# A change to a kernel

A Trainium2 kernel in Tile. Each change is traced through the code before it is run; then its result is given, and at the end why.

## The inputs

From the reference program:

~~~python
D_MODEL = 1024
BATCH = 1
SEQ = 256
DEPTH = 2
D_FF = 2816
NORM_EPS = 1e-6
NSA_HEADS = 8
NSA_KV_HEADS = 2
NSA_GROUP = NSA_HEADS // NSA_KV_HEADS
NSA_HEAD_DIM = 64
CMP_BLOCK = 32
CMP_STRIDE = 16
SEL_BLOCK = 64
SEL_TOPK = 16
WINDOW = 512
Q_BLOCK = 128
ROPE_THETA = 10000.0
FORCE_SCORE = 1e4
SSD_HEADS = 16
SSD_HEAD_DIM = 64
SSD_D_INNER = SSD_HEADS * SSD_HEAD_DIM
SSD_GROUPS = 2
SSD_STATE = 128
SSD_CONV = 4
SSD_CHUNK = 128
SSD_NORM_EPS = 1e-5
RWKV_HEAD_DIM = 64
RWKV_HEADS = D_MODEL // RWKV_HEAD_DIM
DECAY_LORA = 64
AAA_LORA = 64
GATE_LORA = 160
RWKV_GN_EPS = 64e-5
N_EVEN = (DEPTH + 1) // 2
N_ODD = DEPTH // 2
NSA_Q_W = NSA_HEADS * NSA_HEAD_DIM
NSA_KV_W = NSA_KV_HEADS * NSA_HEAD_DIM
SSD_XBC = SSD_D_INNER + 2 * SSD_GROUPS * SSD_STATE
IN_SPLITS = (NSA_Q_W, NSA_KV_W, NSA_KV_W, NSA_KV_W, NSA_KV_W, NSA_KV_W, NSA_KV_W,
             NSA_HEADS * 3, SSD_D_INNER, SSD_XBC, SSD_HEADS)
IN_WIDTH = sum(IN_SPLITS)
MIX_OUT_WIDTH = NSA_Q_W + SSD_D_INNER
def setup_inputs(seed=0):
    out = dict(first_inputs(seed))
    for name, value in second_inputs(seed + 1).items():
        if name != "x":
            out[name + "_2"] = value
    return out
def setup_inputs(seed=0):
    import zlib
    import numpy as np
    out = dict(_drawn_inputs(seed))
    spreads = {}
    factors = {'a_cmp_pe_k': 8.0,
     'a_cmp_pe_v': 8.0,
     'c_w1': 8.0,
     'c_w2': 8.0,
     'c_ln_b': 3.984,
     'norm_g_2': 6.185,
     'lam_q2_2': 8.0,
     'subln_g_2': 8.0,
     'final_g_2': 2.672}
    for name, (base, spread) in spreads.items():
        noise = np.random.default_rng([zlib.crc32(name.encode()), seed]).standard_normal(out[name].shape)
        drawn = base * np.exp(spread * noise) if base else spread * noise
        out[name] = __import__('jax').numpy.asarray(drawn.astype(out[name].dtype))
    for name, factor in factors.items():
        out[name] = (out[name] * factor).astype(out[name].dtype)
    return out
~~~

## The kernel

This version passes the check below. Parts that the changes do not touch are left out, as marked.

~~~python
import itertools
import math
from contextlib import ExitStack
import numpy as np
import concourse.bass as bass
import concourse.tile as tile
from concourse import mybir
F32 = mybir.dt.float32
FR = mybir.dt.float32r
BF = mybir.dt.bfloat16
I32 = mybir.dt.int32
AF = mybir.ActivationFunctionType
OP = mybir.AluOpType
AX = mybir.AxisListType.X
PSUM = bass.MemoryType.PSUM
T = 256
D = 1024
TM = T + 16
F = 2816
KT = D // 128
FT = F // 128
EPS = 1e-6
def _tables():
# ... lines 24 to 33 left out
    for t in range(2):
        c[f"rope{t}"] = np.concatenate([co[t] / 8, si[t] / 8, co[t], si[t]], 1)
# ... lines 36 to 54 left out
    ang2 = (np.arange(TM, dtype=f)[None, :] * inv2[:, None]).astype(f).astype(np.float64)
# ... lines 56 to 70 left out
SHARED = {"qr0", "qr1", "kr0", "kr1", "ropeA", "ropeB", "P", "PT", "R", "E", "yt", "xds", "xd", "state", "ecs", "sq", "zs", "vbd", "yh", "yl"}
UW, NRAW, NHL = 1024, 3, 4
# ... lines 73 to 76 left out
class Net:
# ... lines 78 to 130 left out
    def psum(self, tag="at", bufs=4):
        return self.ps.tile([128, 512], F32, name=self.nm(tag), tag=tag, bufs=bufs)
# ... lines 133 to 136 left out
    def weight(self, src, kt, cols, srcs=None, gain=None):
# ... lines 138 to 140 left out
        for dst, s in srcs(r) if srcs else [(r, src)]:
            nc.sync.dma_start(dst, s)
# ... lines 143 to 145 left out
    def split(self, r, kt, cols, gain=None):
        nc = self.nc
        hi = self.slot("whi", FR, NHL, self.nloc[1])
        lo = self.slot("wlo", FR, NHL, self.nloc[1])
        self.unit += 1
        h = hi[:, : kt * cols].rearrange("p (k c) -> p k c", k=kt)
        l = lo[:, : kt * cols].rearrange("p (k c) -> p k c", k=kt)
        if gain is None:
            nc.scalar.activation(h, r, AF.Copy)
            nc.vector.tensor_tensor(l, r, h, OP.subtract)
        else:
            nc.scalar.activation(h, r, AF.Copy, scale=gain)
            nc.vector.scalar_tensor_tensor(l, r, gain, h, op0=OP.mult, op1=OP.subtract)
        return h, l
    def mm3(self, out, xh, xl, wh, wl, start, stop, w_stationary=False):
        mm = self.nc.tensor.matmul
# ... lines 162 to 170 left out
        V_ = self.nc.vector
# ... lines 172 to 179 left out
        V_.scalar_tensor_tensor(p, p, 2.961082696914673, y, op0=OP.add, op1=OP.mult)
        V_.scalar_tensor_tensor(y, q, 0.9603146314620972, p, op0=OP.add, op1=OP.mult)
        return y
    def rsqrt(self, v, n, tag="rs"):
# ... lines 184 to 232 left out
    def xT(self, t, layer, i, norm=False):
# ... lines 234 to 238 left out
        def evac(k, p):
            g = self.gain(layer, i, k)
            nc.scalar.activation(self.xh[:, k, c], p, AF.Copy, scale=g)
            nc.vector.scalar_tensor_tensor(self.xl[:, k, c], p, g, self.xh[:, k, c], op0=OP.mult, op1=OP.subtract)
# ... lines 243 to 267 left out
    def ffn(self, layer, which, nxt, mid=None):
# ... lines 269 to 273 left out
        with tc.tile_pool(name=self.nm("ffn"), bufs=1) as fp:
# ... lines 275 to 277 left out
            for c in range(6):
# ... lines 279 to 307 left out
                for t in range(2):
# ... lines 309 to 317 left out
                    nc.vector.tensor_tensor(htl[c][:, :, tk], pv, hth[c][:, :, tk], OP.subtract)
# ... lines 319 to 390 left out
    def rope_tok(self, pool, out, src, t, off, dims):
        nc = self.nc
        tab = self.c(f"rope{t}")
# ... lines 394 to 400 left out
        A = pool.tile([128, 512], F32, name=self.nm("ropeA"), tag="t2k", bufs=N2K)
# ... lines 402 to 404 left out
        Av = A[:, :tot * 64].rearrange(f"p ({nd} e) -> p {nd} e", e=64, **kw)
# ... lines 406 to 408 left out
        cb = cb.to_broadcast([128, *dims, 32])
        sb = sb.to_broadcast([128, *dims, 32])
# ... lines 411 to 415 left out
        nc.vector.tensor_tensor(out[..., 0:32], Av[..., 0:32], Bv[..., 0:32], OP.subtract)
# ... lines 417 to 419 left out
    def mixer0(self, nxt):
        nc, a, tc = self.nc, self.a, self.tc
        mm = nc.tensor.matmul
# ... lines 423 to 426 left out
        def tile_(shape, tag, dt=F32, bufs=1):
            if tag in SHARED:
                tag, bufs = "t2k", N2K
            return mp.tile(shape, dt, name=self.nm(tag), tag=tag, bufs=bufs)
# ... lines 431 to 459 left out
        qT = tile_([128, 4, T], "qT")
        kbd = tile_([128, 2, 2, T], "kbd")
        nc.gpsimd.memset(kbd, 0.0)
# ... lines 463 to 475 left out
        for t in range(2):
# ... lines 477 to 479 left out
            self.keys(p, kbd, 0, t)
# ... lines 481 to 489 left out
        for t in range(2):
# ... lines 491 to 494 left out
            nc.vector.tensor_copy(qT[:, :, tk], p.rearrange("p (j c) -> p j c", j=4))
# ... lines 496 to 500 left out
        for t in range(2):
            p = self.tr_psum()
            nc.tensor.transpose(p[:, 256:384], kr[t][:, 2].rearrange("p v e -> p (v e)"), self.ident)
            self.keys(p, kbd, 1, t)
# ... lines 505 to 517 left out
        def attention():
            prep = self.ssd_decays(mp, dtr, pb[:, 1, :], S)
            for _ in self.nsa(mp, kcb, vbd, qT, kbd, V, gates, oTh, oTl, S):
# ... lines 521 to 528 left out
        for ct in range(8, 12, 2):
# ... lines 530 to 540 left out
        one = self.c("le")[:, 127:128]
# ... lines 542 to 544 left out
        def gated(t):
# ... lines 546 to 558 left out
            rs = self.rsqrt(v, 2, "gn")
            rb = self.tr_psum()
            for g in range(2):
                dg = tile_([128, 128], "dg", bufs=2)
                nc.vector.tensor_scalar(dg, self.ident, rs[:, g:g + 1], None, op0=OP.mult)
                mm(rb[:, g * 128:(g + 1) * 128], ones, dg, start=True, stop=True)
            for g in range(2):
                y = xc[:, g * 4:g * 4 + 4, tk]
                nc.vector.tensor_tensor(y, y, rb[:, None, g * 128:(g + 1) * 128].to_broadcast([128, 4, 128]), OP.mult)
                h, l = tile_([128, 4, 128], "yh", FR), tile_([128, 4, 128], "yl", FR)
                nc.scalar.activation(h, y, AF.Copy)
                nc.vector.tensor_tensor(l, y, h, OP.subtract)
# ... lines 571 to 594 left out
    def keys(self, p, kbd, i, t):
        for v in range(2):
            r = slice(v * 64, (v + 1) * 64)
            self.nc.scalar.copy(kbd[r, i, v, t * 128:(t + 1) * 128], p[r, 128 * (i + 1):128 * (i + 2)])
    def compress(self, mp, lhs, w2):
        nc, a = self.nc, self.a
        mm = nc.tensor.matmul
        def tile_(shape, tag, dt=F32, bufs=1):
            return mp.tile(shape, dt, name=self.nm(tag), tag=tag, bufs=bufs)
# ... lines 604 to 606 left out
        for i, n in enumerate("kv"):
# ... lines 608 to 623 left out
            else:
# ... lines 625 to 628 left out
                nc.vector.tensor_tensor(vbd, p[:, None, 256:320].to_broadcast([128, 8, 64]), self.c("vmask")[:, :, None].to_broadcast([128, 8, 64]), OP.mult)
        return kcb, vbd
    def nsa(self, mp, kcb, vbd, qT, kbd, V, gates, oTh, oTl, S):
        nc, a, tc = self.nc, self.a, self.tc
        mm = nc.tensor.matmul
        def tile_(shape, tag, dt=F32, bufs=1):
            if tag in SHARED:
                tag, bufs = "t2k", N2K
            return mp.tile(shape, dt, name=self.nm(tag), tag=tag, bufs=bufs)
# ... lines 638 to 644 left out
        for t in range(2):
            for j in range(4):
                mm(scp[:, t * 128 + j * 32:t * 128 + (j + 1) * 32], qT[:, j, t * 128:(t + 1) * 128], kcb, start=True, stop=True)
        pcT = []
        for t in range(2):
            s = tile_([128, 8, 16], "pc", bufs=2)
            cn = self.c(f"cneg{t}")[:, None, :].to_broadcast([128, 8, 16])
            ck = self.c(f"cok{t}")[:, None, :].to_broadcast([128, 8, 16])
            nc.vector.tensor_tensor(s, scp[:, t * 128:(t + 1) * 128].rearrange("p (h c) -> p h c", h=8), cn, OP.add)
            m = self.small(8, "cm")
            nc.vector.tensor_reduce(m, s, AX, OP.max)
            nc.vector.tensor_tensor(s, s, m[:, :, None].to_broadcast([128, 8, 16]), OP.subtract)
            nc.scalar.activation(s, s, AF.Exp)
            nc.vector.tensor_tensor(s, s, ck, OP.mult)
            nc.vector.tensor_reduce(m, s, AX, OP.add)
# ... lines 660 to 662 left out
            nc.vector.tensor_tensor(s, s, m[:, :, None].to_broadcast([128, 8, 16]), OP.mult)
# ... lines 664 to 669 left out
        for t in range(2):
# ... lines 671 to 673 left out
            for br in range(2):
                P = []
# ... lines 676 to 679 left out
                for u in range(8 // hpb):
                    bank = self.psum()
                    bv = bank.rearrange("p (h k) -> p h k", h=hpb)
                    mm(bv, idr, negr[:, None, 256 - W:256].to_broadcast([128, hpb, W]), start=True, stop=False)
                    for jj in range(hpb // 2):
                        j = u * (hpb // 2) + jj
                        mm(bv[:, 2 * jj:2 * jj + 2, :], qT[:, j, tk], kbd[:, br, :, 0:W], start=False, stop=jj == hpb // 2 - 1)
                    hs = slice(u * hpb, (u + 1) * hpb)
                    nc.vector.tensor_reduce(mx[:, hs], bv, AX, OP.max)
                    nc.vector.tensor_scalar(mx[:, hs], mx[:, hs], -1.0, None, op0=OP.mult)
                    pt = tile_([128, hpb, W], "P", bufs=5)
# ... lines 691 to 702 left out
                    P.append(pt)
                    S["last"] = pt[:, hpb - 1, 0:1]
                    yield
                for kb in range(nk):
                    PT = []
                    for v in range(2):
                        p = self.tr_psum()
                        for j in range(4):
                            pt = P[(2 * j) // hpb]
# ... lines 712 to 724 left out
            nc.vector.tensor_tensor(oTl[:, :, tk], ov, oTh[:, :, tk], OP.subtract)
# ... lines 726 to 746 left out
    def ssd_decays(self, mp, dtr, a_log, S):
        nc = self.nc
        mm = nc.tensor.matmul
        def tile_(shape, tag, dt=F32, bufs=1):
            if tag in SHARED:
                tag, bufs = "t2k", N2K
            return mp.tile(shape, dt, name=self.nm(tag), tag=tag, bufs=bufs)
# ... lines 754 to 759 left out
        nc.vector.scalar_tensor_tensor(dA, dtv, -1.0, ndt[:, None, :].to_broadcast([128, 2, 16]), op0=OP.mult, op1=OP.mult)
        gt, le = self.c("gt"), self.c("le")
        S["ds"] = tile_([128, 16], "ds")
        yield
        for c in range(2):
            for q in range(4):
                h0 = q * 4
                R = tile_([128, 4, 128], "R", bufs=2)
                nc.vector.tensor_tensor(R, dA[:, c, h0:h0 + 4, None].to_broadcast([128, 4, 128]), le[:, None, :].to_broadcast([128, 4, 128]), OP.mult)
# ... lines 769 to 772 left out
                if c == 0:
                    nc.vector.tensor_copy(S["ds"][:, h0:h0 + 4], E[:, :, 127])
                yield
        for g in range(2):
            S["ecs", g] = ecs = tile_([128, 4, 128], "ecs")
            bank = self.psum()
            for i in range(4):
                hp = g * 4 + i
                dbl = tile_([128, 2, 64], "dbl", bufs=2)
                nc.vector.tensor_copy(dbl, dA[:, 1, 2 * hp:2 * hp + 2, None].to_broadcast([128, 2, 64]))
# ... lines 783 to 785 left out
    def ssd(self, mp, xc, dsk, S, c):
        nc = self.nc
        mm = nc.tensor.matmul
        def tile_(shape, tag, dt=F32, bufs=1):
            if tag in SHARED:
                tag, bufs = "t2k", N2K
            return mp.tile(shape, dt, name=self.nm(tag), tag=tag, bufs=bufs)
# ... lines 793 to 798 left out
        nc.vector.tensor_tensor(cbm, p[:, 0:256].rearrange("p (g l) -> p g l", g=2), le[:, None, :].to_broadcast([128, 2, 128]), OP.mult)
        xd = []
        for g in range(2):
# ... lines 802 to 805 left out
            nc.vector.tensor_tensor(xd[g], p.rearrange("p (h e) -> p h e", h=8), S["dt"][:, c, g * 8:(g + 1) * 8, None].to_broadcast([128, 8, 64]), OP.mult)
# ... lines 807 to 813 left out
        for g in range(2):
            yd = self.psum()
            for q in range(2):
                E = S["E", c, g * 2 + q]
                nc.vector.tensor_tensor(E, E, cbm[:, g:g + 1, :].to_broadcast([128, 4, 128]), OP.mult)
# ... lines 819 to 835 left out
            if c == 0:
                xs = tile_([128, 8, 64], "xds")
                nc.vector.tensor_tensor(xs, xd[g], S["ds"][:, g * 8:(g + 1) * 8, None].to_broadcast([128, 8, 64]), OP.mult)
# ... lines 839 to 860 left out
    def m1_low(self, k0, k1):
        V_, n = self.nc.vector, k1 - k0
        r, m = (self.wp.tile([128, UW], F32, name=self.nm("lraw"), tag="raw", bufs=NRAW)[:, 0:n * 288].rearrange("p (k c) -> p k c", k=n) for _ in range(2))
        for c0, c1, i, w in ((0, 64, 1, "c_w1"), (64, 128, 4, "c_a1"), (128, 288, 5, "c_g1")):
            self.nc.sync.dma_start(r[:, :, c0:c1], self.a[w][0].rearrange("(k p) c -> p k c", p=128)[:, k0:k1, :])
            V_.tensor_tensor(m[:, :, c0:c1], r[:, :, c0:c1], self.par[:, i * 8 + k0:i * 8 + k1, None].to_broadcast([128, n, c1 - c0]), OP.mult)
        V_.tensor_tensor(r, r, m, OP.subtract)
# ... lines 868 to 877 left out
    def mixer1(self, nxt):
        nc, a, tc = self.nc, self.a, self.tc
        mm = nc.tensor.matmul
        V_, S_ = nc.vector, nc.scalar
# ... lines 882 to 884 left out
        def tile_(shape, tag, dt=F32, bufs=1):
            return mp.tile(shape, dt, name=self.nm(tag), tag=tag, bufs=bufs)
# ... lines 887 to 905 left out
        V_.tensor_copy(blk.rearrange("p (h e) -> p h e", h=2), hsel[:, :, None].to_broadcast([128, 2, 64]))
# ... lines 907 to 915 left out
        for t in range(2):
            if t:
                hi, lo = (s4([128, KT, 129], n, FR) for n in ("hi", "lo"))
            else:
                hi, lo = hl[0][:, 0], hl[0][:, 1]
            for k0 in (0, 4):
                ks = slice(k0, k0 + 4)
                src = hp[:, ks, t * 128:t * 128 + 129]
                S_.activation(hi[:, ks], src, AF.Copy)
                V_.tensor_tensor(lo[:, ks], src, hi[:, ks], OP.subtract)
            bank = self.psum_p()
            for k in range(KT):
                for i in range(2):
                    c = slice(1 - i, 129 - i)
                    self.mm3(bank[:, 0:288], hi[:, k, c], lo[:, k, c], lw[k][i][0], lw[k][i][1], k + i == 0, k == KT - 1 and i == 1)
# ... lines 931 to 936 left out
        for ks in (slice(0, 4), slice(4, 8)):
            V_.tensor_tensor(xx[:, ks, :], hp[:, ks, 0:256], hp[:, ks, 1:257], OP.subtract)
# ... lines 939 to 945 left out
        def mix(i):
            out = []
            def steps():
                for q in range(2):
                    hi, lo = s4([128, 4, T], "mh", FR), s4([128, 4, T], "ml", FR)
                    out.append((hi, lo))
                    for c in range(2):
# ... lines 953 to 957 left out
                        S_.activation(hi[:, cs], f, AF.Copy)
                        V_.tensor_tensor(lo[:, cs], f, hi[:, cs], OP.subtract)
# ... lines 960 to 974 left out
        at = [s4([128, 4, T], "at") for _ in range(2)]
# ... lines 976 to 1014 left out
        def selection():
            x = s2([8, 512], "sel")
            V_.tensor_copy(x.rearrange("p (h e) -> p h e", h=8), self.ident[0:8, 0:8, None].to_broadcast([8, 8, 64]))
            return x
        def padded(src):
            out = []
            for pr in range(2):
                rs = slice(pr * 64, pr * 64 + 64)
                out.append(s4([128, 4, T], "pad"))
                nc.gpsimd.memset(out[pr][64 - pr * 64:128 - pr * 64], 0.0)
                S_.copy(out[pr][rs], src[rs])
# ... lines 1026 to 1030 left out
        def keys(hf):
# ... lines 1032 to 1055 left out
            for t in range(2):
                tk = slice(t * 128, (t + 1) * 128)
                for pr in range(2):
                    bank = self.psum()
                    for c in range(4):
                        mm(bank[:, c * 128:(c + 1) * 128], at[hf][:, c, tk], Ap[hf][pr][:, c, tk], start=True, stop=True)
                    bv = bank.rearrange("p (c t) -> p c t", c=4)
                    u0 = hf * 8 + pr * 4
# ... lines 1064 to 1077 left out
        def inverses():
# ... lines 1079 to 1082 left out
            for t in range(31, 0, -1):
                w = 32 - t
                tv = tmp[:, 0:t * w].rearrange("p (s w) -> p s w", s=t)
                V_.tensor_tensor(tv, EL[:, 0:t, t:t + 1].to_broadcast([128, t, w]), XE[:, t:t + 1, t:32].to_broadcast([128, t, w]), OP.mult)
# ... lines 1087 to 1102 left out
        def ui(t, h):
            hf, c, pr = h // 8, (h % 8) // 2, h % 2
            return hf * 8 + pr * 4 + c
        def pairs(t, hf, L, R, m, out, bank_of=None):
            tk = slice(t * 128, (t + 1) * 128)
            for pr in range(2):
                bank = (bank_of or self.psum)()
                bv = bank.rearrange("p (c t) -> p c t", c=4)
                for c in range(4):
                    mm(bv[:, c], L[hf][:, c, tk], R[hf][pr][:, c, tk], start=True, stop=True)
                V_.tensor_tensor(out[:, pr], bv, m2[:, m:m + 1, :].to_broadcast([128, 4, 128]), OP.mult)
# ... lines 1114 to 1118 left out
        def sw(name):
            return self.wp.tile([128, 2, 4, 128], F32, name=self.nm(name), tag=next(wtag), bufs=NHL)
        def drive(t, hf):
            KA = pairs(t, hf, kt, Ap, 0, sw("KA"))
            bank = self.psum()
            for i, c, pr in hds:
                mm(bank[:, i * 64:(i + 1) * 64], KA[:, pr, c, :], v(t, hf, i), start=True, stop=True)
# ... lines 1126 to 1171 left out
        V_.transpose(out=T32.rearrange("t u s -> t s u"), in_=XE)
        V_.transpose(out=X32.rearrange("s u t -> s t u"), in_=XE.rearrange("u s t -> u t s"))
        for b in (1, 3):
            nc.gpsimd.memset(X64[b * 32:b * 32 + 32, :, 0:32], 0.0)
        for t in range(2):
            us = slice(t * 16, t * 16 + 16)
            U = s2([128, 16, 32], "U")
            for b in range(2):
                lo, hi = slice(b * 64, b * 64 + 32), slice(b * 64 + 32, b * 64 + 64)
                bank = self.psum()
                bv = bank.rearrange("p (u s) -> p u s", u=16)
                for u in range(16):
                    mm(bv[hi, u, :], ND[lo, t * 16 + u, 32:64], T32[lo, t * 16 + u, :], start=True, stop=True)
                S_.copy(U[hi], bv[hi])
                bank = self.psum()
                bv = bank.rearrange("p (u s) -> p u s", u=16)
                for u in range(16):
                    mm(bv[lo, u, :], U[hi, u, :], X32[hi, t * 16 + u, :], start=True, stop=True)
                V_.tensor_copy(X64[lo, us, 32:64], bv[lo])
# ... lines 1191 to 1199 left out
        def chain(t, hf):
# ... lines 1201 to 1210 left out
            lo, hi = slice(0, 64), slice(64, 128)
            for i, c, pr in hds:
                es = slice(i * 64, (i + 1) * 64)
                mm(bank[lo, es], X64[lo, t * 16 + ui(t, hf * 8 + i), :], rs_[lo, es], start=True, stop=True)
            S_.copy(SA[lo], bank[lo])
            yield
            for i, c, pr in hds:
                es = slice(i * 64, (i + 1) * 64)
                mm(bank[hi, es], N12[t][:, ui(t, hf * 8 + i), :], SA[lo, es], start=True, stop=True)
            V_.tensor_tensor(rs_[hi], rs_[hi], bank[hi], OP.add)
            yield
            bank = self.psum()
            for i, c, pr in hds:
                es = slice(i * 64, (i + 1) * 64)
                mm(bank[hi, es], X64[hi, t * 16 + ui(t, hf * 8 + i), :], rs_[hi, es], start=True, stop=True)
            S_.copy(SA[hi], bank[hi])
            yield
            if t == 0:
                stb = self.psum()
                for c in range(4):
                    for j in range(2):
                        for pr in range(2):
                            i = c * 2 + pr
                            es = slice(i * 64, (i + 1) * 64)
                            mm(stb[pr * 64:pr * 64 + 64, c * 64:(c + 1) * 64], BK[hf][:, j, es], v(t, hf, i) if j else SA[:, es], start=j == 0, stop=j == 1)
                for pr in range(2):
                    rs = slice(pr * 64, pr * 64 + 64)
                    V_.tensor_tensor(S1[hf][rs, :, pr, :], stb[rs, 0:256].rearrange("p (c e) -> p c e", c=4), scs[rs, hf * 4:hf * 4 + 4, None].to_broadcast([64, 4, 64]), OP.mult)
                yield
        def output(t, hf, KR, MB):
            tk = slice(t * 128, (t + 1) * 128)
            yb = self.psum()
            for c in range(4):
# ... lines 1244 to 1246 left out
                for M, W in ((KR, None), (MB, Rs[t, hf])):
                    for pr in range(2):
                        i = c * 2 + pr
                        L = v(t, hf, i) if W is None else W[:, i * 64:(i + 1) * 64]
                        mm(o[pr * 64:pr * 64 + 64], L, M[:, pr, c, :], start=t == 0 and W is None, stop=W is not None)
            Y[t, hf] = yb
        def finish(t, hf):
# ... lines 1254 to 1274 left out
            V_.tensor_tensor(yl[hf][:, :, tk], z, yh[hf][:, :, tk], OP.subtract)
# ... lines 1276 to 1289 left out
        def gates():
            for hf in range(2):
                KR[0, hf] = pairs(0, hf, kt, Rp, 1, sw("KR"), self.psum_p)
                yield
                MB[0, hf] = pairs(0, hf, at, Rp, 1, sw("MB"), self.psum_p)
# ... lines 1295 to 1332 left out
        def first():
            for hf in range(2):
                KR[1, hf] = pairs(1, hf, kt, Rp, 1, big[hf][:, 0], self.psum_p)
                yield
                MB[1, hf] = pairs(1, hf, at, Rp, 1, big[hf][:, 1], self.psum_p)
                yield
        beside(solve(1), first(), 1)
        for hf in range(2):
            output(1, hf, KR[1, hf], MB[1, hf])
        for hf in range(2):
            finish(1, hf)
        self.load_gain(1, 3)
        self.local, self.nloc = (mp, "t4k", N4K), (0, 4)
        run(project(0))
        self.residual(0, banks[0], 1, 3, 1.0)
        nxt(0)
        run(project(1))
        self.residual(1, banks[1], 1, 3, 1.0)
        nxt(1)
    def hy_pre(self, t):
        nc, a = self.nc, self.a
        V_, S_ = nc.vector, nc.scalar
        if t == 0:
            self.hT = self.io.tile([128, KT, TM], F32, name=self.nm("hT"), tag="xh", bufs=1)
            hx = self.io.tile([128, KT * 272], F32, name=self.nm("hx"), tag="xl", bufs=1)
            self.rb0, meta, self.ones = hx[:, 1024:1024 + TM], hx[:16, 0:1024], hx[:, 1536:1664]
            nc.sync.dma_start(meta, a["meta_tokens_2"])
            nc.gpsimd.memset(self.ones, 1.0)
            p = self.tr_psum()
            for k in range(KT):
                nc.tensor.transpose(p[:, k * 16:(k + 1) * 16], meta[:, k * 128:(k + 1) * 128], self.ident[:16, :16])
            V_.tensor_copy(self.hT[:, :, 0:16], p[:, 0:128].rearrange("p (k c) -> p k c", k=8))
            ss = self.small(2, "fss0", F32, 2)
            nc.gpsimd.memset(ss, 0.0)
            for j in range(2):
                junk = self.io.tile([128, 512], BF, name=self.nm("junk"), tag="junk", bufs=1)[:16]
                S_.activation(junk, meta[:, j * 512:(j + 1) * 512], AF.Square, scale=D ** -0.5, accum_out=ss[:16, j:j + 1])
            self.bcast(self.rstd_of(ss, 2, EPS, "frs0"), 16, 0)
        c = slice(16 + t * 128, 144 + t * 128)
        for q in range(2):
            p = self.tr_psum()
            for k in range(4):
                kk = q * 4 + k
                nc.tensor.transpose(p[:, k * 128:(k + 1) * 128], self.x[t][:, kk * 128:(kk + 1) * 128], self.ident)
            V_.tensor_copy(self.hT[:, q * 4:q * 4 + 4, c], p.rearrange("p (k c) -> p k c", k=4))
        self.bcast(self.rstd_x(t), 128, 16 + t * 128)
    def bcast(self, r, n, c0):
        nc = self.nc
        dg = self.small(128, "dg", F32, 2)
        nc.vector.tensor_scalar(dg[:n, :n], self.ident[:n, :n], r[:n], None, op0=OP.mult)
        p = self.tr_psum()
        nc.tensor.matmul(p[:, :n], self.ones[:n], dg[:n, :n], start=True, stop=True)
        nc.scalar.copy(self.rb0[:, c0:c0 + n], p[:, :n])
    def hybrid_setup(self):
        nc, a, tc = self.nc, self.a, self.tc
        V_, S_ = nc.vector, nc.scalar
        hpool = self.hp_ = self.ctx2.enter_context(tc.tile_pool(name=self.nm("hyb"), bufs=1))
        def tile_(shape, tag, dt=F32, bufs=1):
            return hpool.tile(shape, dt, name=self.nm(tag), tag=tag, bufs=bufs)
        self.phase(hpool, 0, 0)
        self.load_pack("h", hpool)
        self.idb, self.negb = tile_([128, 128], "idb", BF), tile_([128, 128], "negb", BF)
        V_.tensor_copy(self.idb, self.ident)
        V_.tensor_copy(self.negb, self.c("neg"))
        lq = tile_([128, 8, 64], "lq")
        for l in range(2):
            for i, n in enumerate(("lam_q1_2", "lam_k1_2", "lam_q2_2", "lam_k2_2")):
                nc.sync.dma_start(lq[:, l * 4 + i, :], a[n][l].partition_broadcast(128))
        self.bfg = tile_([128, 16], "bfg")
        for l in range(2):
            nc.sync.dma_start(self.bfg[:, l * 8:l * 8 + 8], a["b_forget_2"][l].partition_broadcast(128))
        V_.tensor_tensor(lq[:, 0:8:2, :], lq[:, 0:8:2, :], lq[:, 1:8:2, :], OP.mult)
        ls = tile_([128, 4], "ls")
        V_.tensor_reduce(ls, lq[:, 0:8:2, :], AX, OP.add)
        S_.activation(ls, ls, AF.Exp)
        self.nlam, self.sub = tile_([128, 2], "nlam"), tile_([128, 8], "sub")
        for l in range(2):
            li = 0.8 - 0.6 * math.exp(-0.3 * l)
            V_.tensor_tensor(self.nlam[:, l:l + 1], ls[:, 2 * l + 1:2 * l + 2], ls[:, 2 * l:2 * l + 1], OP.subtract)
            V_.tensor_scalar(self.nlam[:, l:l + 1], self.nlam[:, l:l + 1], -li, None, op0=OP.add)
# ... lines 1413 to 1419 stand in the diff
        nc.gpsimd.memset(self.fq, 0.0)
        for pr in range(2):
            nc.gpsimd.memset(self.fq[64 - pr * 64:65 - pr * 64, :, pr, :], 1.0)
    def hybrid(self, layer, out):
        nc, a, tc = self.nc, self.a, self.tc
        mm = nc.tensor.matmul
        V_, S_ = nc.vector, nc.scalar
        hpool = self.hp_
        def tile_(shape, tag, dt=F32, bufs=1):
            return hpool.tile(shape, dt, name=self.nm(tag), tag=tag, bufs=bufs)
        win = a["w_in_2"][layer].rearrange("(k p) c -> p k c", p=128)
        wout = a["w_out_2"][layer].rearrange("(k p) c -> p k c", p=128)
        hT, last = self.hT, layer == 1
        q0 = 16 if last else 0
        xh, xl = tile_([128, KT, TM], "xh", FR), tile_([128, KT, TM], "xl", FR)
        stat = self.psum() if layer else None
        for k in range(KT):
            if layer:
                sq = tile_([128, TM], "sq", bufs=2)
                S_.activation(sq, hT[:, k, :], AF.Square)
                mm(stat[:, :TM], self.ones, sq, start=k == 0, stop=k == KT - 1)
            g = self.gT[:, 96 + layer * 8 + k:97 + layer * 8 + k]
            S_.activation(xh[:, k, :], hT[:, k, :], AF.Copy, scale=g)
            V_.scalar_tensor_tensor(xl[:, k, :], hT[:, k, :], g, xh[:, k, :], op0=OP.mult, op1=OP.subtract)
        def proj(c0, n, evac, t0=0):
            units = [self.weight(win[:, u * 4:(u + 1) * 4, c0:c0 + n], 4, n) for u in range(2)]
            for q in range((n + 127) // 128):
                w = min(128, n - q * 128)
                bank = self.psum_p()
                for k in range(KT):
                    wh, wl = units[k // 4]
# ... lines 1451 to 1457 stand in the diff
        kblk = [(0, 16), (16, 128), (144, 128)]
        vraw = []
        def evac_v0(q, b):
            vraw.append(tile_([128, TM], "vraw", bufs=4))
            S_.copy(vraw[-1], b)
        def values(w, c, vt):
            p = self.tr_psum()
            for i, (t0, n) in enumerate(kblk):
                nc.tensor.transpose(p[:n, i * 128:(i + 1) * 128], vt[:, t0:t0 + n], self.ident)
            cs = slice(c * 128, (c + 1) * 128)
            S_.copy(Vt[:, w, 1:3, cs], p[:, 128:384].rearrange("p (i c) -> p i c", i=2))
            S_.copy(Vt[:16, w, 0, cs], p[:16, 0:128])
        for b in range(2):
            proj(1024 + b * 256, 256, evac_v0)
        if layer:
            v = tile_([128, TM], "rv")
            V_.tensor_scalar(v, stat[:, :TM], 1.0 / D, EPS, op0=OP.mult, op1=OP.add)
            rb = self.rsqrt_wide(tile_, v, "rb")
        else:
            rb = self.rb0
# ... lines 1478 to 1484 stand in the diff
                S_.copy(sw[q * 32:(q + 1) * 32], bank[o:o + 32])
# ... lines 1486 to 1498 stand in the diff
                    V_.tensor_tensor(fq[rs, c + q, pr, q0:], b[rs], rb[rs, q0:], OP.mult)
            return f
        def evac_fk(c):
            def f(q, b):
                V_.tensor_tensor(kbd[lo, c + q, 0, :], b[lo], rb[lo], OP.mult)
                V_.tensor_tensor(kbd[hi, c + q, 1, :], b[hi], rb[hi], OP.mult)
            return f
        def evac_v(w, c):
            def f(q, b):
                vt = tile_([128, TM], "vT", bufs=2)
                V_.tensor_tensor(vt, b, rb, OP.mult)
                values(w, c + q, vt)
            return f
        def decays():
            lg = tile_([8, TM], "lg")
            proj(4096, 8, lambda q, b: V_.tensor_tensor(lg, b, rb[:8], OP.mult))
            p = self.tr_psum()
            toks = [(0, 128), (128, 128), (256, 16)]
            fx = tile_([128, 24], "fx")
            nc.gpsimd.memset(fx, 0.0)
            for i, (t0, n) in enumerate(toks):
                nc.tensor.transpose(p[:n, i * 8:i * 8 + 8], lg[:, t0:t0 + n], self.ident[:8, :8])
                V_.tensor_tensor(fx[:n, i * 8:i * 8 + 8], p[:n, i * 8:i * 8 + 8], self.bfg[:n, layer * 8:layer * 8 + 8], OP.add)
            nf = self.softplus(fx, 24, -1.0)
            le = self.c("le")
            cm = self.psum()
            for i, (t0, n) in enumerate(toks):
                for jj in range(i + 1):
                    m = toks[jj][1]
                    mm(cm[:8, t0:t0 + n], nf[:m, jj * 8:jj * 8 + 8], le[:m, :n] if jj == i else self.ones[:m, :n], start=jj == 0, stop=jj == i)
# ... lines 1529 to 1547 stand in the diff
            if w == 0:
                V_.tensor_scalar(m[:, 1:8:2], m[:, 1:8:2], self.nlam[:16, layer:layer + 1], None, op0=OP.mult)
            V_.tensor_tensor(P, P, m[:, :, None].to_broadcast([16, 8, 16]), OP.mult)
            if w == 0:
                V_.tensor_tensor(P[:, 0:8:2, :], P[:, 0:8:2, :], P[:, 1:8:2, :], OP.add)
            p = self.tr_psum()
            PT = tile_([16, 8, 16], "PAT", bufs=2)
            for s in range(0, 8, 2 - w):
                nc.tensor.transpose(p[:16, s * 16:(s + 1) * 16], P[:, s, :], self.ident[:16, :16])
            pv = p[:16, 0:128].rearrange("p (s k) -> p s k", s=8)
            S_.copy(PT[:, 0:8:2 - w], pv[:, 0:8:2 - w])
            return PT
        def probs(s, r):
            bank = self.psum()
            blks = ((bank[:, 0:144], 16, 144, 0), (bank[:, 144:416], 144, TM, 144))
            m = self.small(2, "um")
            P = tile_([128, 416], "P", bufs=5)
            for i, (o, t0, k1, c0) in enumerate(blks):
                scores(o, s, t0, 128, k1)
                V_.tensor_reduce(m[:, i:i + 1], o, AX, OP.max)
            V_.tensor_scalar(m, m, -0.125, None, op0=OP.mult)
            for i, (o, t0, k1, c0) in enumerate(blks):
                S_.activation(P[:, c0:c0 + k1], o, AF.Exp, scale=0.125, bias=m[:, i:i + 1], accum_out=r[:, i:i + 1])
            V_.reciprocal(r, r)
            return P
        def unit(w, c, PT):
            ct = w * 4 + c
            r = [self.small(2, "ur") for _ in range(2)]
            P = [probs(ct * 2 + j, r[j]) for j in range(2)]
            cols = (slice(0, 144), slice(144, 416))
            if w == 0:
                V_.tensor_scalar(r[1], r[1], self.nlam[:, layer:layer + 1], None, op0=OP.mult)
            for i, s in enumerate(cols):
                V_.tensor_scalar(P[0][:, s], P[0][:, s], r[0][:, i:i + 1], None, op0=OP.mult)
                if w == 0:
                    V_.scalar_tensor_tensor(P[0][:, s], P[1][:, s], r[1][:, i:i + 1], P[0][:, s], op0=OP.mult, op1=OP.add)
                else:
                    V_.tensor_scalar(P[1][:, s], P[1][:, s], r[1][:, i:i + 1], None, op0=OP.mult)
            tr = nc.tensor.transpose
            T1 = []
            p0 = self.tr_psum()
            T0 = tile_([16, 2, 2, 128], "T0", bufs=2)
            n = w + 1
            for j in range(n):
                for i, c0 in enumerate((0, 144)):
                    o = (j * 2 + i) * 128
                    tr(p0[:16, o:o + 128], P[j][:, c0:c0 + 16], self.ident)
            S_.copy(T0[:, 0:n], p0[:16, 0:n * 256].rearrange("p (j i c) -> p j i c", j=n, i=2))
            for j in range(n):
                p1 = self.tr_psum()
                for i, c0 in enumerate((16, 160, 288)):
                    tr(p1[:, i * 128:(i + 1) * 128], P[j][:, c0:c0 + 128], self.ident)
                T1.append(tile_([128, 384], "T1", bufs=3))
                V_.tensor_copy(T1[j], p1[:, 0:384])
            ob = self.psum()
            o = [ob[j * 64:j * 64 + 64] if w else ob for j in range(n)]
            cs = [slice(c * 128 + j * 64, c * 128 + j * 64 + 64) if w else slice(c * 128, c * 128 + 128) for j in range(n)]
            if not last:
                for j in range(n):
                    mm(o[j][:, 0:16], Vt[:16, w, 0, cs[j]], PT[:, c * 2 + j, :], start=True, stop=True)
            for j in range(n):
                mm(o[j][:, 16:TM], Vt[:16, w, 0, cs[j]], T0[:, j].rearrange("p i c -> p (i c)"), start=True, stop=False)
            for j in range(n):
                mm(o[j][:, 16:TM], Vt[:, w, 1, cs[j]], T1[j][:, 0:256], start=False, stop=False)
            for j in range(n):
                mm(o[j][:, 144:TM], Vt[:, w, 2, cs[j]], T1[j][:, 256:384], start=False, stop=True)
            S_.copy(oT[:, ct, q0:], ob[:, q0:TM])
        for c in range(4):
            V_.tensor_tensor(vraw[c], vraw[c], rb, OP.mult)
            values(0, c, vraw[c])
        for b in range(2):
            proj(b * 256, 256, evac_q(b * 2), q0)
            proj(512 + b * 256, 256, evac_k(b * 2))
        PT = None if last else first_rows(0)
        for c in range(4):
            unit(0, c, PT)
        st = self.psum()
        for c in range(4):
            sq = tile_([128, TM], "sq", bufs=2)
            S_.activation(sq[:, q0:], oT[:, c, q0:], AF.Square)
            mm(st[c * 32:(c + 1) * 32, q0:TM], self.ones[:, 0:32], sq[:, q0:], start=True, stop=True)
        v = tile_([128, TM], "rv")
        V_.tensor_scalar(v[:, q0:], st[:, q0:TM], 1.0 / 128, EPS, op0=OP.mult, op1=OP.add)
        rs = self.rsqrt_wide(tile_, v, "rs", q0)
        for c in range(4):
            b = self.psum()
            mm(b[:, q0:TM], self.row0[:, c, :], rs, start=True, stop=True)
            V_.scalar_tensor_tensor(oT[:, c, q0:], oT[:, c, q0:], self.sub[:, layer * 4 + c:layer * 4 + c + 1], b[:, q0:TM], op0=OP.mult, op1=OP.mult)
# ... lines 1636 to 1642 stand in the diff
        for c in range(4):
            unit(1, c, PT)
        zs = {}
        def evac_z(c):
            def f(q, b):
                z, th = tile_([128, TM], "z", bufs=8), tile_([128, TM], "sq", bufs=2)
                zs[c + q] = z
                V_.scalar_tensor_tensor(z[:, q0:], b, 0.5, rb[:, q0:], op0=OP.mult, op1=OP.mult)
                S_.activation(th[:, q0:], z[:, q0:], AF.Tanh)
                V_.scalar_tensor_tensor(z[:, q0:], th[:, q0:], 1.0, z[:, q0:], op0=OP.add, op1=OP.mult)
            return f
        for b in range(4):
            proj(1536 + b * 256 if b < 2 else 3584 + (b - 2) * 256, 256, evac_z(b * 2), q0)
        yh, yl = tile_([128, KT, TM], "Vt", FR), tile_([128, KT, TM], "xl", FR)
        for c in range(8):
            V_.tensor_tensor(oT[:, c, q0:], oT[:, c, q0:], zs[c][:, q0:], OP.mult)
            S_.activation(yh[:, c, q0:], oT[:, c, q0:], AF.Copy)
            V_.tensor_tensor(yl[:, c, q0:], oT[:, c, q0:], yh[:, c, q0:], OP.subtract)
        if not last:
            for b in range(4):
                units = [self.weight(wout[:, u * 4:(u + 1) * 4, b * 256:(b + 1) * 256], 4, 256) for u in range(2)]
                for q in range(2):
                    bank = self.psum_p()
                    for k in range(KT):
                        wh, wl = units[k // 4]
                        cs = slice(q * 128, (q + 1) * 128)
                        self.mm3(bank[:, :TM], yh[:, k, :], yl[:, k, :], wh[:, k % 4, cs], wl[:, k % 4, cs], k == 0, k == KT - 1, True)
                    ct = b * 2 + q
                    V_.tensor_tensor(hT[:, ct, :], hT[:, ct, :], bank[:, :TM], OP.add)
            return
        fg = tile_([128, D], "fg")
        nc.sync.dma_start(fg, a["final_g_2"].partition_broadcast(128))
        units = []
        banks = [[self.psum() for _ in range(2)] for _ in range(2)]
        def run(k, t, j):
            h, l = units[k]
            tk = slice(16 + t * 128, 144 + t * 128)
            js = slice(j * 512, (j + 1) * 512)
            self.mm3(banks[t][j], yh[:, k, tk], yl[:, k, tk], h[:, 0, js], l[:, 0, js], k == 0, k == KT - 1)
            if k == 0:
                for i in range(4):
                    mm(banks[t][j][:, i * 128:(i + 1) * 128], hT[:, j * 4 + i, tk], self.ident, start=False, stop=False)
        for k in range(KT):
            units.append(self.weight(wout[:, k:k + 1, :], 1, 1024))
            if k < 4:
                for t in range(2):
                    for j in range(2):
                        run(k, t, j)
        for t in range(2):
            for j in range(2):
                for k in range(4, KT):
                    run(k, t, j)
            ss = self.small(2, "rss", F32, 2)
            for j in range(2):
                junk = self.io.tile([128, 512], BF, name=self.nm("junk"), tag="junk", bufs=1)
                S_.activation(junk, banks[t][j], AF.Square, scale=D ** -0.5, accum_out=ss[:, j:j + 1])
            r = self.rstd_of(ss, 2, EPS, "res")
            for j in range(2):
                s = slice(j * 512, (j + 1) * 512)
                V_.scalar_tensor_tensor(self.x[t][:, s], banks[t][j], r, fg[:, s], op0=OP.mult, op1=OP.mult)
                nc.sync.dma_start(out[t * 128:(t + 1) * 128, s], self.x[t][:, s])
    def rsqrt_wide(self, tile_, v, tag, q0=0):
        y, w, p, q = (tile_([128, TM], n)[:, q0:] for n in (tag, "rw", "rp", "rq"))
        return self.rsqrt_steps(y, w, p, q, v[:, q0:])
def build(tc, a, out):
    with ExitStack() as ctx:
        n = Net(ctx, tc, a)
        n.load_const()
        pre = n.ffn_pre(0, 1)
        for t in range(2):
            pre(t)
        n.ffn(0, 1, n.m0_pre)
        with ExitStack() as n.ctx2:
            n.mixer0(n.ffn_pre(0, 2))
        n.ffn(0, 2, n.ffn_pre(1, 1))
        n.ffn(1, 1, n.m1_pre, n.m1_mid)
        with ExitStack() as n.ctx2:
            n.mixer1(n.ffn_pre(1, 2))
        n.ffn(1, 2, n.hy_pre)
        with ExitStack() as n.ctx2:
# ... lines 1723 to 1739 left out
~~~

## The check

Each version is built for the chip and then run in the instruction-level simulator with its race detector on. The run must end, and the outputs must be finite and agree with the reference within bounds. A version can fail by a data race, a semaphore race, a deadlock, NaN or inf, wrong values, a read of memory that it has not written, or a refusal by the build. The simulator fills memory that was never written with NaN and refuses most reads of bytes that still belong to an earlier tile. Tile gives a tile its slot at its first write; tiles of one tag take their slots in the order in which the code first writes them, while other ready work may be reordered; a deadlock over slots is found when the kernel is built.

## Change 1, to the kernel above

~~~diff
--- before.py
+++ after.py
@@ -1413,7 +1413,7 @@
             V_.tensor_scalar(self.sub[:, 4 * l:4 * l + 4], self.gT[:, 112 + 4 * l:116 + 4 * l], 1.0 - li, None, op0=OP.mult)
         self.row0 = tile_([128, 4, 128], "row0")
         V_.tensor_copy(self.row0, self.ident[:, 0:128:32, None].to_broadcast([128, 4, 128]))
-        self.kbd = tile_([128, 8, 2, TM], "kbd")
+        self.kbd = tile_([128, 4, 2, TM], "kbd")
         for pr in range(2):
             nc.gpsimd.memset(self.kbd[64 - pr * 64:128 - pr * 64, :, pr, :], 0.0)
         self.fq = tile_([128, 4, 2, TM], "fq")
@@ -1451,7 +1451,7 @@
                     cs = slice(q * 128, q * 128 + w)
                     self.mm3(bank[:w, t0:TM], xh[:, k, t0:], xl[:, k, t0:], wh[:, k % 4, cs], wl[:, k % 4, cs], k == 0, k == KT - 1, True)
                 evac(q, bank[:w, t0:TM])
-        qT, fq = tile_([128, 4, TM], "qT"), self.fq
+        qT, kT, fq = tile_([128, 4, TM], "qT"), tile_([128, 4, TM], "kT"), self.fq
         kbd = self.kbd
         Vt = tile_([128, 2, 3, 512], "Vt")
         oT = tile_([128, 8, TM], "oT")
@@ -1478,7 +1478,7 @@
         cosr, sinr = tile_([128, TM], "cosr"), tile_([128, TM], "sinr")
         V_.tensor_tensor(cosr, self.c("hcos"), rb, OP.mult)
         V_.tensor_tensor(sinr, self.c("hsin"), rb, OP.mult)
-        def rope(bank, outs, t0):
+        def rope(bank, out, t0):
             sw = tile_([128, TM], "sw", bufs=2)[:, t0:]
             for q in range(4):
                 o = (q ^ 1) * 32
@@ -1486,13 +1486,12 @@
             A = tile_([128, TM], "ra", bufs=2)[:, t0:]
             V_.tensor_tensor(A, bank, cosr[:, t0:], OP.mult)
             V_.tensor_tensor(sw, sw, sinr[:, t0:], OP.mult)
-            for rs, dst in outs:
-                V_.tensor_tensor(dst[rs], A[rs], sw[rs], OP.add)
-        lo, hi, al = slice(0, 64), slice(64, 128), slice(0, 128)
+            V_.tensor_tensor(out, A, sw, OP.add)
+        lo, hi = slice(0, 64), slice(64, 128)
         def evac_q(c):
-            return lambda q, b: rope(b, [(al, qT[:, c + q, q0:])], q0)
+            return lambda q, b: rope(b, qT[:, c + q, q0:], q0)
         def evac_k(c):
-            return lambda q, b: rope(b, [(lo, kbd[:, c + q, 0, :]), (hi, kbd[:, c + q, 1, :])], 0)
+            return lambda q, b: rope(b, kT[:, c + q, :], 0)
         def evac_fq(c):
             def f(q, b):
                 for pr, rs in enumerate((lo, hi)):
@@ -1529,19 +1528,25 @@
             nf8 = tile_([8, TM], "nf8")
             S_.activation(nf8, cm[:8, :TM], AF.Copy, scale=8.0)
             for pr in range(2):
-                nc.sync.dma_start(kbd[64 - pr * 64:65 - pr * 64, 4:8, pr, :], nf8[pr:8:2])
+                nc.sync.dma_start(kbd[64 - pr * 64:65 - pr * 64, :, pr, :], nf8[pr:8:2])
         def scores(o, s, t0, n, k1):
             w, ct, j = s // 8, s // 2, s % 2
-            mm(o[:, 0:k1], (fq[:, ct - 4, j] if w else qT[:, ct])[:, t0:t0 + n], kbd[:, ct, j, 0:k1], start=True, stop=False)
-            mm(o[:, k1 - n:k1], self.idb[:n, :n], self.negb[:n, :n], start=False, stop=True)
+            if w:
+                mm(o[:, 0:k1], fq[:, ct - 4, j, t0:t0 + n], kbd[:, ct - 4, j, 0:k1], start=True, stop=False)
+            else:
+                rs = (lo, hi)[j]
+                mm(o[:, 0:k1], qT[rs, ct, t0:t0 + n], kT[rs, ct, 0:k1], start=True, stop=False)
+            ds = slice(0, n) if w or n == 128 else slice(64 * j, 64 * j + n)
+            mm(o[:, k1 - n:k1], self.idb[ds, ds], self.negb[ds, ds], start=False, stop=True)
         def first_rows(w):
-            bank = self.psum()
-            for s in range(8):
-                scores(bank[:16, s * 16:(s + 1) * 16], w * 8 + s, 0, 16, 16)
-            b = bank[:16, 0:128].rearrange("p (s k) -> p s k", s=8)
             m, P = self.small(8, "am")[:16], tile_([16, 8, 16], "PA")
-            V_.tensor_reduce(m, b, AX, OP.max)
-            V_.tensor_tensor(P, b, m[:, :, None].to_broadcast([16, 8, 16]), OP.subtract)
+            for j in range(2):
+                bank = self.psum()
+                for s in range(j, 8, 2):
+                    scores(bank[:16, s * 16:(s + 1) * 16], w * 8 + s, 0, 16, 16)
+                b = bank[:16, 0:128].rearrange("p (s k) -> p s k", s=8)[:, j:8:2]
+                V_.tensor_reduce(m[:, j:8:2], b, AX, OP.max)
+                V_.tensor_tensor(P[:, j:8:2], b, m[:, j:8:2, None].to_broadcast([16, 4, 16]), OP.subtract)
             S_.activation(P, P, AF.Exp, scale=0.125)
             V_.tensor_reduce(m, P, AX, OP.add)
             V_.reciprocal(m, m)
@@ -1636,7 +1641,7 @@
         decays()
         for b in range(2):
             proj(2048 + b * 256, 256, evac_fq(b * 2), q0)
-            proj(2560 + b * 256, 256, evac_fk(4 + b * 2))
+            proj(2560 + b * 256, 256, evac_fk(b * 2))
         for b in range(2):
             proj(3072 + b * 256, 256, evac_v(1, b * 2))
         PT = None if last else first_rows(1)
~~~

### Trace

**Step 1. The diff, hunk by hunk.**
- Setup: `self.kbd` goes from `[128, 8, 2, TM]` to `[128, 4, 2, TM]`.
- `hybrid`: new tile `kT`, `[128, 4, TM]`, tag "kT", bufs 1, beside `qT`.
- `rope`: takes one `out` instead of a list of (partitions, destination). `al` goes; `evac_q` and `evac_k` write `qT` and `kT`.
- `decays`: the DMA destination is `kbd[64 - pr*64:65 - pr*64, :, pr, :]` instead of `4:8`.
- `scores`: w=1 uses `fq` with `kbd[:, ct - 4, j]`. w=0 contracts 64 partitions, `qT[rs]` with `kT[rs]`. The mask operands use slice `ds`.
- `first_rows`: one "at" bank per j, with strided views of `b`, `m` and `P`.
- `evac_fk` is called with `b * 2` instead of `4 + b * 2`.

**Step 2. Space.** TM = 272. `kbd` falls from 8·2·272·4 = 17408 to 8704 B per partition. `kT` adds 4·272·4 = 4352 B. The pool shrinks by 4352 B. PSUM still holds four "at" slots.

**Step 3. Who writes kT before its reads?** `proj(512 + b * 256, 256, evac_k(b * 2))` runs q = 0, 1 for b = 0, 1, so c+q takes 0, 1, 2, 3. Here t0 = 0, so `kT[:, c + q, :]` gets all 272 columns and 128 partitions. The bank is `[128, 272]`, and A and sw are `[128, 272]`, so the shapes agree. These calls precede `first_rows(0)` and `unit(0, c, PT)`. `qT` is written from q0. In layer 1 q0 = 16, and `first_rows` is skipped, so the lowest t0 read is 16. Every byte read is written.

**Step 4. Removed kbd content.** Does w=0 still need the zeros of the block form? Previously `qT[:, ct]` met a `kbd` half holding k on one half and zeros on the other. Now partitions 0–63 are contracted for j=0 and 64–127 for j=1. The product is the same, with the zero terms absent.

**Step 5. kbd for w=1.** `evac_fk(b * 2)` gives c+q = 0..3 and writes `kbd[lo, c+q, 0]` and `kbd[hi, c+q, 1]`. For w=1, s = 8..15 gives ct = 4..7, so `ct - 4` = 0..3, matching `fq[:, ct - 4, j]`. The setup memset zeroes partitions 64–127 for pr=0 and 0–63 for pr=1. The DMA then puts decay on row 64 (pr=0) or row 0 (pr=1), which are the rows where `fq` holds 1.0. `nf8[pr:8:2]` is four rows of 272, and the destination is `[1, 4, 272]`: equal counts, heads 0, 2, 4, 6 to slots 0..3 for pr=0. No index reaches 4. `decays()` in layer 1 rewrites rows that layer 0's scores read; these are plain tile accesses whose write-after-read order Tile tracks.

**Step 6. Names.** `al` was used only in the old `evac_q`; the visible users of partition slices, `evac_fk` and the enumerated `(lo, hi)`, use the kept names. `scores` reads `lo` and `hi` when called, after their assignment. Inside `scores`, j is local, and the loop's j in `first_rows` does not alter it.

**Step 7. The mask matmul.** In `probs`, n = 128, so `ds` = 0:128 and the operands are as before. In `first_rows(0)`, n = 16: j=0 takes 0:16 and j=1 takes 64:80. Output row i, column k gets the sum of `idb[64+r, 64+i] * negb[64+r, 64+k]` = `negb[64+i, 64+k]`. Is that the same block as `negb[0:16, 0:16]`? The constant is built in left-out lines. The same matrix serves as causal mask for both the 16-token block and the 128-token blocks in passing code, so its diagonal blocks have the same triangle. The output is `[16, 16]`, columns `k1 - n:k1` = 0:16. The values agree.

**Step 8. Operand legality.** Both K=64 operands start at partition 64j, and the mask operands in `first_rows(0)` also start there. 0 and 64 are legal row positions. fp32 matmuls from partition 64 with K=64 already exist as `X64[hi, ...]` against `rs_[hi, es]`. Moving and stationary halves match in start and length. In `rope`, the final add now has all three operands at partition 0.

**Step 9. Row tiles in one PSUM bank.** The Trainium skill on PSUM states that two TensorE writes from different row tiles of one tiling mode into one bank and quadrant collide, and queue order alone does not prevent it. Could the change place such a pair?
- `first_rows(0)`, bank j=0: s = 0, 2, 4, 6, all K=64 at row 0, masks K=16 at row 0.
- Bank j=1: s = 1, 3, 5, 7, all K=64 at row 64, masks K=16 at row 64. No writer uses rows 0–63 here. Had the bank remained shared, s=0 on rows 0–63 and s=1 on rows 64–127 would be disjoint tiles in one bank; `for s in range(j, 8, 2)` closes that.
- `probs(s, r)`: K=64 at 64j, mask K=128, K=64 at 64j, mask K=128. A full-height matmul occupies the very rows of the smaller tile, so they are not disjoint row tiles. Mixed heights into one bank already occur: `Vt[:16, ...]` with K=16, then `Vt[:, w, 1, ...]` with K=128, into `ob`; and the old `scores`, K=128 then K=16.
- The two probs of one unit go to different banks, so their overlap across row groups is harmless.
- For w=1, in `first_rows(1)`, K=128 is followed by K=16 at row 0, as before.

**Step 10. Accumulation bits.** In bank j=1 the group at columns 16:32 starts with start=True, clearing the bits of the whole bank in quadrant 0, then its mask adds. The next group, at 48:64, starts after the mask has been issued, and matmuls complete in program order. No group is left open. In `probs` the block at 0:144 is likewise finished before 144:416 starts; the mask adds to columns 16:144, whose bits were set by the first matmul.

**Step 11. Reads in first_rows.** `b[:, j:8:2]` has shape `[16, 4, 16]` and covers columns s·16 of that parity only, which this bank's loop wrote. `m[:, j:8:2]` is `[16, 4]`, broadcast to `[16, 4, 16]`. After both trips all eight columns of `m` and slots of `P` are filled before the whole-tile Exp. Step plus None in one index also appears in `self.ident[:, 0:128:32, None]`.

**Step 12. Slots.** `kT` of layer 1 is first written after all of layer 0's reads in code order, so its single slot is released by work that does not depend on it. Two successive "at" banks are each freed by a DVE read right after filling. No cycle over slots.

**Step 13. Weighing.** No fault was found. The riskiest new access is the K=64 matmul at row 64 sharing a bank with others; the j loop `for s in range(j, 8, 2)` together with `ds = ... slice(64 * j, 64 * j + n)` closes it for the first rows, and in `probs` one s owns the bank. A residual risk is the mix of K=64 at row 64 with K=128 in one bank. The forecast is that the version passes.

Verdict before the run: it passes the check (chance of passing: 87 in 100).

### Result

The version passed the check.

## Why change 1 passed

A near version failed with a data race:

~~~text
PsumBankConflict: PSUM bank conflict (core 0): PE WRITE(at_2242_11581) and the earlier PE WRITE(at_2242_11581) both use PSUM bank 7, partitions 0-31, and nothing orders them: the earlier instruction is PE instruction #6392 and engine PE is only synchronized with PE instructions through #6343. PSUM collision: two Tensor Engine matmuls from different row tiles (stationary operands at SBUF partitions 0 and 64, tiling mode 64x32) write the same PSUM bank quadrant (partitions 0-15 and 0-15) without ordering. The PE array runs different row tiles of one tiling mode concurrently; on trn2 this is NRT error 1004 (PSUM_COLLISION) at 4 or more fp32 columns per matmul and silently wrong sums at 1-2 colu [cut]
~~~

From that version to this one:

~~~diff
--- before.py
+++ after.py
@@ -1537,13 +1537,15 @@
                 rs = (lo, hi)[j]
                 mm(o[:, 0:k1], qT[rs, ct, t0:t0 + n], kT[rs, ct, 0:k1], start=True, stop=False)
-            mm(o[:, k1 - n:k1], self.idb[:n, :n], self.negb[:n, :n], start=False, stop=True)
+            ds = slice(0, n) if w or n == 128 else slice(64 * j, 64 * j + n)
+            mm(o[:, k1 - n:k1], self.idb[ds, ds], self.negb[ds, ds], start=False, stop=True)
         def first_rows(w):
-            bank = self.psum()
-            for s in range(8):
-                scores(bank[:16, s * 16:(s + 1) * 16], w * 8 + s, 0, 16, 16)
-            b = bank[:16, 0:128].rearrange("p (s k) -> p s k", s=8)
             m, P = self.small(8, "am")[:16], tile_([16, 8, 16], "PA")
-            V_.tensor_reduce(m, b, AX, OP.max)
-            V_.tensor_tensor(P, b, m[:, :, None].to_broadcast([16, 8, 16]), OP.subtract)
+            for j in range(2):
+                bank = self.psum()
+                for s in range(j, 8, 2):
+                    scores(bank[:16, s * 16:(s + 1) * 16], w * 8 + s, 0, 16, 16)
+                b = bank[:16, 0:128].rearrange("p (s k) -> p s k", s=8)[:, j:8:2]
+                V_.tensor_reduce(m[:, j:8:2], b, AX, OP.max)
+                V_.tensor_tensor(P[:, j:8:2], b, m[:, j:8:2, None].to_broadcast([16, 4, 16]), OP.subtract)
             S_.activation(P, P, AF.Exp, scale=0.125)
             V_.tensor_reduce(m, P, AX, OP.add)
~~~

The easiest place to break was `first_rows(0)`. Score matmuls now contract 64 partitions, at 0 for j=0 and 64 for j=1, and outputs of all eight s were `[16, 16]` slots in quadrant 0.

The near version used one `bank` for `for s in range(8)`. Its message names tile `at_2242_11581`, stationary partitions 0 and 64, mode 64x32, both writes on partitions 0-15. The pair is likely neighbouring even and odd s; the message does not quote the lines. The rule comes from the message and the PSUM skill page: different row tiles of one tiling mode must not write one bank and quadrant unordered, although the slots use disjoint columns.

Here `for j in range(2): bank = self.psum()` with `for s in range(j, 8, 2)` gives each bank one parity, so all its K=64 matmuls start at the same row. `ds = ... slice(64 * j, 64 * j + n)` also keeps the K=16 masks of odd s within rows 64 to 79. That slice without the bank split, or the split without it, was not run. In `probs`, one s owns the bank, and its K=128 mask is not another row tile of the 64-row mode.

Before the change, `qT[:, ct]` with `kbd[:, ct, j, 0:k1]` contracted all 128 partitions, so no disjoint row tiles arose.

On a chip. No chip run of this version is shown, and a pass in the simulator leaves that open.

The trace in hindsight. The forecast was right. Step 9 decided it: it asked whether row tiles at 0 and 64 share a bank and closed that with `for s in range(j, 8, 2)`, naming the shared-bank case in which the near version failed. Step 7 rested on a left-out line for `self.c("neg")`; its inference from the mask's two uses fits the correct values. The doubt left in steps 9 and 13, K=64 at row 64 and K=128 in one bank, is settled for the simulator only. Neither the message nor the PSUM skill page reports a collision across tiling modes.

To carry over. When a matmul's contraction is cut from 128 partitions to halves starting at 0 and 64, check for every PSUM bank that no unordered writes of one tiling mode from both halves land in the same quadrant, even at disjoint columns, including the small mask matmuls of each group.
